# A change to a kernel

A Trainium2 kernel in raw Bass. Each change is traced through the code before it is run; then its result is given, and at the end why.

## The inputs

From the reference program:

~~~python
D_MODEL = 2048
BATCH = 1
SEQ = 128
DEPTH = 1
DEC_BATCH = 1
DEC_SEQ = 512
PAST_LEN = 128
GRID_W = 64
A_HEADS = 16
A_KV_HEADS = 4
A_GROUP = A_HEADS // A_KV_HEADS
A_HEAD_DIM = 64
A_WIDTH = A_HEADS * A_HEAD_DIM
A_KV_WIDTH = A_KV_HEADS * A_HEAD_DIM
WINDOW = 128
BLOCK = 128
ROPE_BASE = 10000.0
M_HEADS = 4
M_HEAD_DIM = 256
M_WIDTH = M_HEADS * M_HEAD_DIM
M_CHUNK = 64
EPS = 1e-6
NEG_INF = -1e30
SPLITS = (A_WIDTH, A_KV_WIDTH, A_KV_WIDTH, A_WIDTH,
          M_WIDTH, M_WIDTH, M_WIDTH, M_WIDTH, M_WIDTH, 4 * M_HEADS,
          D_MODEL, D_MODEL)
IN_WIDTH = sum(SPLITS)
kernel_name = 'hybrid_mlstm_swa_diffusion_step'
_drawn_inputs = setup_inputs
def setup_inputs(seed: int = 0) -> dict:
    key = jax.random.key(seed)
    ks = jax.random.split(key, 20)
    f32 = jnp.float32
    def nrm(k, shape, scale=1.0):
        return jax.random.normal(k, shape, f32) * scale
    H = M_HEADS
    forget_bias = jnp.linspace(3.0, 6.0, H, dtype=f32)
    zeros_h = jnp.zeros((H,), f32)
    b_gates = nrm(ks[13], (DEPTH, 4 * H), 0.01) + jnp.concatenate([zeros_h, forget_bias, zeros_h, forget_bias])[None, :]
    return {
        'x_prompt': nrm(ks[0], (BATCH, SEQ, D_MODEL)),
        'x_sample': nrm(ks[1], (DEC_BATCH, DEC_SEQ, D_MODEL)),
        'cache_k': nrm(ks[2], (DEC_BATCH, DEPTH, PAST_LEN, A_KV_HEADS, A_HEAD_DIM)),
        'cache_v': nrm(ks[3], (DEC_BATCH, DEPTH, PAST_LEN, A_KV_HEADS, A_HEAD_DIM)),
        'state_C': nrm(ks[4], (DEC_BATCH, DEPTH, 2, M_HEADS, M_HEAD_DIM, M_HEAD_DIM), 0.1),
        'state_n': nrm(ks[5], (DEC_BATCH, DEPTH, 2, M_HEADS, M_HEAD_DIM), 0.1),
        'state_m': nrm(ks[6], (DEC_BATCH, DEPTH, 2, M_HEADS)),
        'c': nrm(ks[7], (DEC_BATCH, D_MODEL)),
        'c_ctx': nrm(ks[8], (D_MODEL,)),
        'w_ada': nrm(ks[9], (DEPTH, D_MODEL, 3 * D_MODEL), 0.5 * D_MODEL ** -0.5),
        'b_ada': nrm(ks[10], (DEPTH, 3 * D_MODEL), 0.02),
        'norm_pre_w': 1.0 + nrm(ks[11], (DEPTH, D_MODEL), 0.02),
        'norm_post_w': 1.0 + nrm(ks[12], (DEPTH, D_MODEL), 0.02),
        'w_in': nrm(ks[14], (DEPTH, D_MODEL, IN_WIDTH), D_MODEL ** -0.5),
        'b_gates': b_gates,
        'mlstm_norm_w': 1.0 + nrm(ks[15], (DEPTH, M_WIDTH), 0.02),
        'attn_sink': nrm(ks[16], (DEPTH, A_HEADS), 0.5),
        'w_proj_a': nrm(ks[17], (DEPTH, M_WIDTH, D_MODEL), M_WIDTH ** -0.5),
        'w_proj_b': nrm(ks[18], (DEPTH, A_WIDTH, D_MODEL), A_WIDTH ** -0.5),
        'w_out': nrm(ks[19], (DEPTH, D_MODEL, D_MODEL), D_MODEL ** -0.5),
    }
def setup_inputs(seed=0):
    import zlib
    import numpy as np
    out = dict(_drawn_inputs(seed))
    spreads = {}
    factors = {'state_n': 4.036,
     'state_m': 2.704,
     'norm_post_w': 24.817,
     'mlstm_norm_w': 24.791,
     'attn_sink': 33.924,
     'cache_k': 5.813,
     'cache_v': 4.86}
    for name, (base, spread) in spreads.items():
        noise = np.random.default_rng([zlib.crc32(name.encode()), seed]).standard_normal(out[name].shape)
        drawn = base * np.exp(spread * noise) if base else spread * noise
        out[name] = __import__('jax').numpy.asarray(drawn.astype(out[name].dtype))
    for name, factor in factors.items():
        out[name] = (out[name] * factor).astype(out[name].dtype)
    return out
~~~

## The kernel

This version passes the check below. Parts that the changes do not touch are left out, as marked.

~~~python
from contextlib import ExitStack
import numpy as np
import concourse.bass as bass
from concourse import mybir
F32 = mybir.dt.float32
F32R = mybir.dt.float32r
ALU = mybir.AluOpType
ACT = mybir.ActivationFunctionType
AX_X = mybir.AxisListType.X
P = 128
D = 2048
KT = D // P
LAT, CTX = 512, 128
TOK = LAT + CTX
HALF_TOK = TOK // 2
NB = LAT // P
A_HEADS, KV_HEADS, HD = 16, 4, 64
M_HEADS, MD = 4, 256
EPS = 1e-6
NEG = -1e30
SCALE = HD ** -0.5
KSCALE = MD ** -0.5
COL_M = 2560
COL_SCAN = 7680
COL_MERGE = 7696
RB_K, RB_V, RB_Z = 8, 10, 12
# ... lines 27 to 42 stand in the diff
START = []
for _j in range(8):
    START += [("ada", _j, _q) for _q in range(8)]
    if _j >= 2:
        START.append(("tiles", _j - 2, 0))
START += [("tiles", 6, 0), ("tiles", 7, 0)]
N_START = len(START)
def start_at(kind, j, q=0):
    return START.index((kind, j, q))
START_PE = []
for _g, (_kind, _j, _q) in enumerate(START):
    if _kind == "ada":
        START_PE.append((_g, None))
        if _j >= 3 and _q in (1, 3):
# ... lines 57 to 90 left out
def shape_constants():
    t = np.zeros((P, C_END), np.float32)
    row, col = np.arange(P)[:, None], np.arange(P)[None, :]
    t[:, C_IDENT:C_IDENT + P] = row == col
    t[:, C_TRIF:C_TRIF + P] = np.where(row <= col, 0.0, NEG)
    t[:, C_TRIB:C_TRIB + P] = np.where(row >= col, 0.0, NEG)
    t[0:4, C_SEL:C_SEL + 2] = np.array([[1, 0], [0, 1], [1, 0], [0, 1]], np.float32)
    t[:, C_PERM:C_PERM + P] = np.where(col % 32 < 16, -1.0 * (row == col + 16), 1.0 * (row == col - 16))
    left, right, full = np.where(col >= row, 0.0, NEG), np.where(col <= row, 0.0, NEG), np.full((P, P), NEG)
    for i, (lo, hi) in enumerate(((full, right), (left, right), (left, full))):
        t[:, C_BAND + 512 * i:C_BAND + 512 * i + P] = lo
        t[:, C_BAND + 512 * i + 256:C_BAND + 512 * i + 384] = hi
# ... lines 103 to 123 left out
def hybrid_layer(nc, x_prompt, x_sample, cache_k, cache_v, state_C, state_n, state_m, c, c_ctx, w_ada, b_ada,
                 norm_pre_w, norm_post_w, w_in, b_gates, mlstm_norm_w, attn_sink, w_proj_a, w_proj_b, w_out,
                 constants, y_prompt, y_sample, new_k, new_v, new_C, new_n, new_m):
    proj = nc.dram_tensor("proj_dram", (RB_ALL * P, TOK), F32, kind="Internal").ap()
# ... lines 128 to 133 left out
    with ExitStack() as ctx:
# ... lines 135 to 138 left out
        bank = [ctx.enter_context(nc.psum_tensor(f"bank{i}", [P, 512], F32)) for i in range(8)]
        ab = bank[4:8]
        XH = sb("XH", [P, KT, TOK], F32R)
        XL = sb("XL", [P, KT, TOK], F32R)
# ... lines 143 to 147 left out
        WH = sb("WH", [P, 2, 1024], F32R)
        WL = sb("WL", [P, 2, 1024], F32R)
# ... lines 150 to 192 left out
        wide_h = XH[:, 12:16, :].rearrange("p k t -> p (k t)")
        wide_l = XL[:, 12:16, :].rearrange("p k t -> p (k t)")
        start_wh = [WH[:, 0, :], WH[:, 1, :], wide_h[:, 0:1024], wide_h[:, 1024:2048]] + [
# ... lines 196 to 203 left out
        XHP = XH[:, :, :].rearrange("p (i e) t -> p i e t", e=2)
        XLP = XL[:, :, :].rearrange("p (i e) t -> p i e t", e=2)
# ... lines 206 to 282 left out
        hi_done, lo_done, w_used = sem("hi_done"), sem("lo_done"), sem("w_used")
# ... lines 284 to 308 left out
        def xt_rows(k0, n):
            return XLF[:, k0:k0 + n, :] if k0 < 12 else XTG[:, k0 - 12:k0 - 12 + n, :]
        def w_slot(g):
            return g % 2 if g < 2 * T_PAIR else (g + 1) % 2
        def out_weights(n, q):
            if n == 3 and q >= 6:
                ks = slice(2 * q - 12, 2 * q - 10)
                return [x[:, ks, :].rearrange("p k t -> p (k t)")[:, 0:1024] for x in (XH, XL)]
            return [w[:, (q + 1) % 2, :] for w in (WH, WL)]
# ... lines 318 to 325 left out
        def _(sp):
# ... lines 327 to 361 left out
            def in_tile(t, i, col):
                for x in range(2):
                    g = 2 * t + x
                    slot = g % 4
                    if isinstance(i, int) and g + i < 4:
                        start_read(max(p for p in range(N_START) if p % START_RAW == slot))
                        lo = None
                    else:
                        lo = 2 * i + (g - 3)
                    w_half(lo, g, slot, w_in_v[:, 8 * x:8 * x + 8, bass.ds(col, P)])
            for t in range(T_PAIR):
                in_tile(t, 0, P * (t + 2))
            def pair_pieces(t, i, col, odd):
                for x in (0, 1, 2, 3) if t == T_PAIR else (3, 0, 1, 2):
                    n, e = x % 2, x // 2
                    g = 2 * t + x
                    src = w_in_v[:, e:KT:2, bass.ds(col + P * n, P)]
                    if x == 3 and odd:
                        sp.wait_ge(lo_done, 2 * i + (g - 7))
                        sp.dma_start(EX.rearrange("p (k n) -> p k n", k=8), src).then_inc(raw_ex, 16)
                    else:
                        if x == 0 and t > T_PAIR:
                            sp.wait_ge(s_ready, 2 * i + (2 * t - 2 * T_PAIR))
                        else:
                            sp.wait_ge(lo_done, 2 * i + (g - 7 if x == 3 and t > T_PAIR else g - 3))
                        sp.dma_start(RAW[:, x, :].rearrange("p (k n) -> p k n", k=8), src).then_inc(raw_in[x], 16)
            sp.wait_ge(start_lo, N_SPLIT)
            pair_pieces(T_PAIR, 0, P * (T_PAIR + 2), False)
            with sp.Fori(0, PAIRS // 2) as i:
                for b in range(2):
                    t = T_PAIR + 2 + 2 * b
                    pair_pieces(t, 4 * i, 4 * P * i + P * (t + 2), b == 0)
            def key_loads(g):
                sp.wait_ge(w_used, 2 * T_L1)
                sp.wait_ge(cols_done, 1)
                for i in range(2):
                    sp.wait_ge(tiles_spilled[i], 16)
                    sp.wait_ge(spilled[i], 16 * (RB_MQ // 2))
                if g:
                    sp.wait_ge(neg_max, 10 * g)
                rows = proj[HD * g + RB_K * P:HD * g + RB_K * P + HD, :]
                for e in range(2):
                    sp.dma_start(KK[HD * e:HD * e + HD, P:P + LAT], rows[:, 0:LAT]).then_inc(att_in, 16)
                sp.dma_start(QT, proj[256 * g:256 * g + 256, :].rearrange("(c p) t -> p c t", p=P)).then_inc(att_in, 16)
                for e in range(2):
                    sp.dma_start(KK[HD * e:HD * e + HD, 768:896], rows[:, LAT:TOK]).then_inc(att_in, 16)
                    sp.dma_start(CKG[:, HD * e:HD * e + HD], cache_k[0, 0, :, g, :]).then_inc(att_in, 16)
                sp.dma_start(VVT[0:HD, :], proj[HD * g + RB_V * P:HD * g + RB_V * P + HD, :]).then_inc(att_in, 16)
                sp.dma_start(SINK, attn_sink[0, 4 * g:4 * g + 4].partition_broadcast(P)).then_inc(att_in, 16)
            def value_loads(g):
                if g:
                    sp.wait_ge(o_psum, 10 * g)
                sp.dma_start(VA[:, 5, :], cache_v[0, 0, :, g, :]).then_inc(att_vz, 16)
                sp.wait_ge(yb_done, 10 * g + 1)
                sp.dma_start(ZT, proj[256 * g + RB_Z * P:256 * g + RB_Z * P + 256, :].rearrange("(c p) t -> p c t", p=P))\
                    .then_inc(att_vz, 16)
            def kv_stores(g):
                sp.wait_ge(kvo_ready, g + 1)
                sp.dma_start(new_k[0, 0, :, g, :], KO).then_inc(kv_out, 16)
                sp.dma_start(new_v[0, 0, :, g, :], VA[:, NB, :]).then_inc(kv_out, 16)
            for t in range(L1_TILES):
# ... lines 423 to 433 stand in the diff
                    sp.wait_ge(there, h + 1)
                    for cc in range(2):
                        sp.dma_start(new_C[0, 0, r, h, cc * P:(cc + 1) * P, :], CA[:, r, cc, 0:MD])\
                            .then_inc(ml_state_out, 16)
                        sp.dma_start(new_n[0, 0, r, h, cc * P:(cc + 1) * P].rearrange("(p o) -> p o", o=1),
                                     CA[:, r, cc, MD:MD + 1]).then_inc(ml_state_out, 16)
            def state_loads(h):
                sp.wait_ge(ml_state_out, 128 * h + 16)
                for r in range(2):
                    sp.dma_start(CA[:, r, :, 0:MD],
                                 state_C[0, 0, r, h, :, :].rearrange("(c p) v -> p c v", p=P)).then_inc(ml_sv, 16)
                    for cc in range(2):
                        sp.dma_start(CA[:, r, cc, MD:MD + 1],
                                     state_n[0, 0, r, h, cc * P:(cc + 1) * P].rearrange("(p o) -> p o", o=1))\
                            .then_inc(ml_sv, 16)
            def head_loads(h):
                sp.wait_ge(yb_done, 10 * KV_HEADS + 1)
                sp.wait_ge(kv_out, 32 * KV_HEADS + 16)
                for i in range(2):
                    sp.wait_ge(spilled[i], 16 * (T_L1 // 2))
# ... lines 454 to 459 left out
            for h in range(M_HEADS):
                for k in range(L2_TILES):
                    in_tile(T_L2 + L2_TILES * h + k, 0, COL_MERGE + P * (16 + L2_TILES * h + k))
# ... lines 463 to 472 left out
            def merge_half(i, k, x):
                g = 2 * (T_MERGE + k) + x
                w_half(4 * i + (g - 3), g, g % 4, (w_pa_v, w_pb_v)[x][:, :, bass.ds(P * k + 2 * P * i, P)])
            def out_piece(n, q):
                g = 2 * T_OUT + q
# ... lines 478 to 483 left out
            with sp.Fori(0, 7) as i:
# ... lines 485 to 493 left out
            with sp.Fori(1, 4) as n:
# ... lines 495 to 505 left out
        def _(pool):
# ... lines 507 to 513 left out
            def spill(t, i, row):
                pool.wait_ge(out_ready, i + (t + 1))
                pool.dma_start(proj[bass.ds(row * P, P), :], OUTS[:, t % 2, :]).then_inc(spilled[t % 2], 16)
# ... lines 517 to 535 left out
                pool.dma_start(proj[i * P:(i + 1) * P, :], OUTS[:, i, :]).then_inc(tiles_spilled[i], 16)
            pool.wait_ge(tiles_out, 3)
            pool.dma_start(proj[RB_SCAN * P:RB_SCAN * P + 16, :], SCN[0:16, :]).then_inc(scan_spilled, 16)
            pool.wait_ge(scan_spilled, 16)
            for r, tile in ((0, GI), (4, GF), (8, GI), (12, GF)):
                at = 32 * (r // 8)
                pool.dma_start(tile[at:at + 4, :], proj[RB_SCAN * P + r:RB_SCAN * P + r + 4, :]).then_inc(scan_in, 16)
            for t in range(T_PAIR):
                spill(t, 0, t + 2)
                if t == 2:
                    pool.wait_ge(scan_rows, 1)
                    for r in range(2):
                        at = 32 * r
                        end = TOK - 1 if r == 0 else LAT
                        pool.dma_start(rrow[4 * r:4 * r + 4, :], GF[at:at + 4, :]).then_inc(scan_stored, 16)
                        pool.dma_start(new_m[0, 0, r].rearrange("(p o) -> p o", o=1),
                                       GM[at:at + 4, end:end + 1]).then_inc(scan_stored, 16)
            def spill_pair(i, j):
                row = 4 * i + (T_PAIR + 2 * j + 2)
                pool.wait_ge(sums, 12 * i + (6 * j + 6))
                pool.dma_start(proj[bass.ds(row * P, P), :], OUTS[:, 0, :]).then_inc(spilled[0], 16)
                pool.wait_ge(out_ready, 4 * i + (T_PAIR + 2 * j + 2))
                pool.dma_start(proj[bass.ds(row * P + P, P), :], OUTS[:, 1, :]).then_inc(spilled[1], 16)
            spill_pair(0, 0)
            with pool.Fori(0, PAIRS // 2) as i:
                for j in (1, 2):
                    spill_pair(i, j)
            pool.wait_ge(w_used, 2 * T_L1)
            pool.wait_ge(scan_stored, 16 * 4)
            pool.wait_ge(cols_done, 1)
            pool.dma_start(AC, constants[:, C_PERM:C_END]).then_inc(aconst_in, 16)
            chain.link(nc.gpsimd.memset(KK[:, 0:P], 0.0))
            nc.gpsimd.memset(KK[:, P + LAT:2 * P + LAT], 0.0).then_inc(pads_zero, 1)
            for t in range(L1_TILES):
                if t == L1_TILES - 1:
                    pool.wait_ge(yb_done, 10 * KV_HEADS + 1)
                    pool.wait_ge(kv_out, 32 * KV_HEADS + 16)
                    nc.gpsimd.memset(VT[:, :, MD:MD + 1], 1.0).then_inc(ones_col, 1)
                spill(T_L1 + t, 0, RB_GA + t)
            def head_rows(rb, h):
                return proj[bass.ds(2 * P * h + rb * P, 2 * P), :].rearrange("(c p) t -> p c t", p=P)
            with pool.Fori(0, M_HEADS) as h:
                for k in range(L2_TILES):
                    if k == 2:
                        for i in range(2):
                            pool.wait_ge(spilled[i], 16 * (T_L2 // 2))
                        pool.wait_ge(ml_ub, h + 1)
                        pool.wait_ge(ml_kw, h + 1)
                        pool.dma_start(MK, head_rows(RB_MO, h)).then_inc(ml_gates_in, 16)
                        pool.dma_start(MVT, head_rows(RB_MZ, h)).then_inc(ml_gates_in, 16)
                        pool.wait_ge(ml_var, h + 1)
                        nc.gpsimd.tensor_tensor(MRS, MVAR[:, :, 1], HP[:, 0:1].to_broadcast([P, 5]),
                                                ALU.pow).then_inc(ml_rs, 1)
                    spill(T_L2 + k, L2_TILES * h, RB_GB + k + L2_TILES * h)
            pool.wait_ge(ml_ya, M_HEADS + 1)
            pool.wait_ge(spilled[0], 16 * ((T_MERGE + 1) // 2))
            pool.wait_ge(spilled[1], 16 * (T_MERGE // 2))
            def merge_gates(j, u):
                for gi, rb in ((0, RB_GA), (1, RB_GB)):
# ... lines 595 to 602 left out
            with pool.Fori(1, 8) as i:
# ... lines 604 to 609 left out
            for b in range(5):
                if b == 3:
                    pool.wait_ge(lo_done, 2 * T_END)
# ... lines 613 to 618 left out
        def _(act):
            def hi(i, per, gs):
                slot = gs % 4
                ex = RAW3_LESS if slot == 3 and gs >= 2 * T_L1 else 0
                act.wait_ge(raw_in[slot], 4 * per * i + (16 * (gs // 4 + 1) - ex))
                if isinstance(i, int) and per * i + gs < 2:
                    act.wait_ge(start_used, last_in(gs))
                elif gs == 2 * T_L1:
                    act.wait_ge(p_used, 6 * PAIRS)
                else:
                    act.wait_ge(w_used, per * i + (gs - 1))
                nc.scalar.activation(WH[:, w_slot(gs), :], RAW[:, slot, :], ACT.Copy).then_inc(hi_done, 1)
            def evac(i, t):
                act.wait_ge(w_used, 2 * i + (2 * t + 2))
# ... lines 633 to 636 left out
                for n in range(2):
                    ins = nc.scalar.activation(OUTS[:, t % 2, n * HALF_TOK:(n + 1) * HALF_TOK],
                                               bank[2 * (t % 2) + n][:, 0:HALF_TOK], ACT.Copy)
# ... lines 640 to 666 left out
            def high_u(k):
                act.wait_ge(u_done, k + 1)
                nc.scalar.activation(XH[:, k, :], xt_rows(k, 1)[:, 0, :], ACT.Copy).then_inc(u_hi, 1)
            def tiles_evac(i):
                act.wait_ge(tiles_done, i + 1)
                for n in range(2):
                    cs = slice(n * HALF_TOK, (n + 1) * HALF_TOK)
                    out, rows = (OUTS[:, i, cs], slice(0, P)) if i < 2 else (SCN[0:16, cs], slice(0, 16))
                    ins = nc.scalar.activation(out, bank[2 * i + n][rows, 0:HALF_TOK], ACT.Copy)
# ... lines 676 to 690 left out
            hi(0, 0, 0)
            for k in range(12, KT):
                modulate(k)
            hi(0, 0, 1)
# ... lines 695 to 699 left out
            for t in range(1, T_PAIR):
                hi(0, 0, 2 * t)
                evac(0, t - 1)
                hi(0, 0, 2 * t + 1)
# ... lines 704 to 712 left out
            def pair_hi(i, j, p):
                at = lambda n, k: 2 * n * i + (n * j + k)
                x = pair_slot(p)
                if p == PR_A11 or p == PR_A12:
                    act.wait_ge(raw_in[x], at(16, 16 * (T_PAIR // 2 + 1)))
# ... lines 718 to 721 left out
                if p == PR_A11 and isinstance(i, int) and j == 0:
                    act.wait_ge(w_used, 2 * T_PAIR - 1)
                elif p == PR_A12:
                    act.wait_ge(w_used, at(4, 2 * T_PAIR))
                else:
                    act.wait_ge(p_used, at(6, 0 if p == PR_A11 else p - 1))
                ins = nc.scalar.activation(WH[:, (j + p) % 2, :], pair_raw(j, p), ACT.Copy)
# ... lines 729 to 732 left out
            def pair_copy(i, j):
                at = lambda n, k: 2 * n * i + (n * j + k)
                act.wait_ge(p_used, at(6, PR_A11 + 1))
                act.wait_ge(spilled[0], at(16, 16 * (T_PAIR // 2)))
                nc.scalar.activation(OUTS[:, 0, 0:HALF_TOK], pair_bank(j, PR_A11)[:, 0:HALF_TOK],
                                     ACT.Copy).then_inc(snap, 1)
            def pair(i, j):
# ... lines 740 to 749 left out
                if isinstance(i, int) and j == PAIRS - 1:
                    hi(0, 0, 2 * T_L1)
# ... lines 752 to 756 left out
            evac(0, T_PAIR - 1)
            pair(0, 0)
            with act.Fori(0, PAIRS // 2 - 1) as i:
                for j in (1, 2):
                    pair(i, j)
            for j in (PAIRS - 2, PAIRS - 1):
# ... lines 763 to 767 left out
                nc.scalar.activation(SE, SE, ACT.Exp)
                for e in range(2):
                    ins = nc.scalar.activation(PR[:, par, e, 0:cols], PR[:, par, e, 0:cols], ACT.Exp,
                                               bias=NM[:, e:e + 1], accum_out=RSUM[:, e:e + 1])
                ins.then_inc(probs, 1)
            def copy_pt(kv, u):
                act.wait_ge(probs_t, 10 * kv + (u + 1))
                if u >= 1:
                    act.wait_ge(o_psum, 10 * kv + u)
                lo, cols = (P, 512) if u < 2 else (0, 512) if u < 8 else (0, P)
                for e in range(2):
                    ins = nc.scalar.activation(PT[:, e, lo:cols], ab[2 + e][:, lo:cols], ACT.Copy)
                ins.then_inc(probs_t_sb, 1)
            def z_sigmoid(kv):
# ... lines 782 to 795 stand in the diff
                    if u == -1:
                        z_sigmoid(kv)
                    if 0 <= u < 10:
                        soft(kv, u)
            with act.Fori(0, M_HEADS) as h:
                def decays():
                    act.wait_ge(ml_pre, h + 1)
                    for r in range(2):
                        for i in range(NB):
                            lo = p_at(r, i, i)
                            off = (p_at(r, i, i + 1), (i + 1) * P, LAT) if r == 0 else (p_at(r, i, 0), 0, i * P)
                            nc.scalar.activation(PM[r][:, lo:lo + P], PM[r][:, lo:lo + P], ACT.Exp, bias=COLH[:, i, r:r + 1])
                            if off[2] > off[1]:
                                nc.scalar.activation(PM[r][:, off[0]:off[0] + off[2] - off[1]], RB[:, r, off[1]:off[2]],
# ... lines 810 to 817 left out
                for r in range(4 * L2_TILES):
                    s, part = divmod(r, 2)
                    if part == 0:
                        hi(h, 2 * L2_TILES, 2 * T_L2 + s + 1)
                        if s % 2 == 0:
                            evac(L2_TILES * h, T_L2 + s // 2 - 1)
# ... lines 824 to 830 left out
            def high_y(ks, done):
                for k in ks:
                    nc.scalar.activation(XH[:, k, :], Y[:, k, :], ACT.Copy).then_inc(done, 1)
            act.wait_ge(ml_ya, M_HEADS + 1)
            act.wait_ge(w_used, 2 * T_MERGE - 1)
            high_y(range(8), y_hi)
            evac(0, T_MERGE - 1)
            hi(0, 0, 2 * T_MERGE + 1)
            act.wait_ge(w_used, 2 * T_MERGE)
# ... lines 840 to 843 left out
            with act.Fori(0, 7) as i:
                for u in range(2):
                    sigmoids(i, u)
                    hi(i, 4, 2 * (T_MERGE + u) + 2)
                    hi(i, 4, 2 * (T_MERGE + u) + 3)
            sigmoids(7, 0)
            hi(7, 4, 2 * T_MERGE + 2)
            hi(7, 4, 2 * T_MERGE + 3)
            sigmoids(7, 1)
            hi(0, 0, 2 * T_OUT)
            act.wait_ge(merged, 8 + 1)
            act.wait_ge(w_used, 2 * T_OUT - 1)
            high_y(range(8), m_hi)
            hi(0, 0, 2 * T_OUT + 1)
            act.wait_ge(merged, 16 + 1)
            act.wait_ge(w_used, 2 * T_OUT)
# ... lines 860 to 869 left out
            for q in range(1, 8):
                hi(0, 0, 2 * T_OUT + 1 + q)
            act.wait_ge(m_lo, KT)
            for n in range(3):
                for b in range(5):
                    out_square(n, b)
                for q in range(8 if n < 2 else 3):
                    hi(0, 0, 2 * T_OUT + 9 + 8 * n + q)
            for q in LAST_PIECES:
                if q < 6:
                    hi(0, 0, 2 * T_OUT + 24 + q)
                else:
                    act.wait_ge(raw_in[q % 4], 16 * ((2 * T_OUT + 24 + q) // 4 + 1) - (RAW3_LESS if q % 4 == 3 else 0))
                    act.wait_ge(w_used, 2 * T_OUT + 24 + q - 5)
# ... lines 884 to 887 left out
        def _(dve):
            chain = Chain(dve, dve_chain)
            V = nc.vector
            def lo(i, per, gs):
                dve.wait_ge(hi_done, per * i + (gs + 1))
                V.tensor_tensor(WL[:, w_slot(gs), :], RAW[:, gs % 4, :], WH[:, w_slot(gs), :].bitcast(F32),
# ... lines 894 to 938 left out
            def low_u(k):
                dve.wait_ge(u_hi, k + 1)
                V.tensor_tensor(XL[:, k, :], xt_rows(k, 1)[:, 0, :], XH[:, k, :].bitcast(F32),
# ... lines 942 to 963 left out
            for k in range(12, KT):
                dve.wait_ge(u_done, k + 1)
                dve.wait_ge(start_used, WIDE_FREE)
                V.tensor_copy(XH[:, k, :], xt_rows(k, 1)[:, 0, :]).then_inc(u_hi, 1)
# ... lines 968 to 979 left out
            def scans(r):
                at = slice(32 * r, 32 * r + 4)
                for c0, c1 in ((0, LAT), (LAT, TOK)):
                    cs = slice(c0, c1) if r == 0 else slice(c1 - 1, c0 - 1 if c0 else None, -1)
                    first = M0R[at, :] if c0 == 0 else 0.0
                    V.tensor_tensor_scan(GB[at, cs], GT[at, cs], GT[at, cs], 0.0, ALU.add, ALU.bypass)
                    chain.link(V.tensor_tensor_scan(GM[at, cs], GT[at, cs], GI[at, cs], first, ALU.add, ALU.max))
# ... lines 987 to 993 left out
            def block_of_u(out, e, h, c):
                cs, ts = slice(4 * c, 4 * c + 4), slice(h * HALF_TOK, (h + 1) * HALF_TOK)
# ... lines 996 to 1010 left out
            def t4_raw(c):
# ... lines 1012 to 1014 left out
                V.tensor_tensor(th[3], XHP[:, cs, 1, 0:HALF_TOK].bitcast(F32), TH[1][:, cs, :].bitcast(F32),
                                ALU.subtract)
                chain.link(V.tensor_tensor(tl[3], XLP[:, cs, 1, 0:HALF_TOK].bitcast(F32), TL[1][:, cs, :].bitcast(F32),
# ... lines 1018 to 1050 left out
            def pair_lo(i, j, p):
                at = lambda n, k: 2 * n * i + (n * j + k)
                if p == PR_A22:
                    dve.wait_ge(hi_done, at(4, 2 * T_PAIR + 4))
# ... lines 1055 to 1057 left out
                V.tensor_tensor(WL[:, w, :], pair_raw(j, p), WH[:, w, :].bitcast(F32), ALU.subtract)\
                    .then_inc(p_lo if p < PR_S3 else lo_done, 2 if p == PR_S3 else 1)
            def s1(i, j):
                at = lambda n, k: 2 * n * i + (n * j + k)
                dve.wait_ge(raw_in[1], at(16, 16 * (T_PAIR // 2 + 1)))
                if j % 2:
                    dve.wait_ge(raw_ex, 16 * i + 16 * (j // 2 + 1))
                else:
                    dve.wait_ge(raw_in[3], 16 * i + 16 * (T_PAIR // 2 + j // 2 + 1))
# ... lines 1067 to 1081 left out
            def add(i, j, out, x, p, before, done, n=1):
                at = lambda n, k: 2 * n * i + (n * j + k)
                cols = lambda o, h: OUTS[:, o, h * HALF_TOK:(h + 1) * HALF_TOK]
                if before:
                    dve.wait_ge(sums, at(6, before))
                if p == PR_A22:
                    dve.wait_ge(w_used, at(4, 2 * T_PAIR + 4))
                else:
                    dve.wait_ge(p_used, at(6, p + 1))
                V.tensor_tensor(cols(*out), pair_bank(j, p)[:, 0:HALF_TOK], cols(*x), ALU.add).then_inc(done, n)
# ... lines 1092 to 1096 left out
            def sums_b(i, j):
                at = lambda n, k: 2 * n * i + (n * j + k)
                dve.wait_ge(spilled[1], at(16, 16 * (T_PAIR // 2)))
# ... lines 1100 to 1106 left out
            def pair(i, j):
# ... lines 1108 to 1132 left out
                if isinstance(i, int) and j == PAIRS - 1:
                    lo(0, 0, 2 * T_L1)
# ... lines 1135 to 1141 left out
            with dve.Fori(0, PAIRS // 2 - 1) as i:
                for j in (1, 2):
                    pair(i, j)
            for j in (PAIRS - 2, PAIRS - 1):
# ... lines 1146 to 1185 left out
                dve.wait_ge(probs, 10 * kv + (u + 1))
                chain.link(V.tensor_tensor(RDEN[u % 2], RSUM, SE, ALU.add))
                chain.link(V.reciprocal(RDEN[u % 2], RDEN[u % 2]))
            def normalise(kv, u):
                dve.wait_ge(o_psum, 10 * kv + (u + 1))
                if u >= 1:
                    dve.wait_ge(ot_psum, 10 * kv + u)
                for e in range(2):
                    ins = V.tensor_scalar(OB[:, HD * e:HD * e + HD], ab[2][:, HD * e:HD * e + HD],
                                          RDEN[u % 2][:, e:e + 1], None, ALU.mult)
                ins.then_inc(o_ready, 1)
            def gated(kv, u):
                n, pair = u // 2, u % 2
# ... lines 1199 to 1206 stand in the diff
                    if u == -2:
                        prepare(kv)
                    if 0 <= u < 10:
# ... lines 1210 to 1216 stand in the diff
                        normalise(kv, u - 1)
                    if 0 <= u < 10:
                        denominators(kv, u)
            dve.wait_ge(m0_in, 16)
            with dve.Fori(0, M_HEADS) as h:
                chain.enter(h, PER_HEAD)
                def small():
                    dve.wait_ge(ml_ya, h + 1)
                    for q in range(4):
                        V.tensor_copy(COLH[:, :, q:q + 1], COLS[:, :, bass.ds(h + 32 * q, 1)])
                    V.tensor_copy(M0H[:, :], M0B[:, :, h])
                    V.tensor_copy(MNH[:, :], VC[:, bass.ds(2 * h + 80, 2)])
                def token_major():
# ... lines 1230 to 1287 left out
                for r in range(4 * L2_TILES):
                    s, part = divmod(r, 2)
# ... lines 1290 to 1341 left out
                    if part:
                        lo(h, 2 * L2_TILES, 2 * T_L2 + s + 1)
                chain.leave(M_HEADS)
            def low_y(ks, high, done):
                for k in ks:
                    dve.wait_ge(high, k + 1)
                    V.tensor_tensor(XL[:, k, :], Y[:, k, :], XH[:, k, :].bitcast(F32), ALU.subtract).then_inc(done, 1)
            low_y(range(8), y_hi, y_lo)
            lo(0, 0, 2 * T_MERGE + 1)
            low_y(range(8, KT), y_hi, y_lo)
            def merge(i, u):
                dve.wait_ge(merged, 2 * i + u + 1)
                dve.wait_ge(w_used, 4 * i + (2 * (T_MERGE + u) + 2))
                dve.wait_ge(sig_done, 2 * i + (u + 1))
                for gi in range(2):
                    for n in range(2):
                        cs = slice(n * HALF_TOK, (n + 1) * HALF_TOK)
                        ins = V.tensor_tensor(MT[:, gi, cs], bank[4 * u + 2 * gi + n][:, 0:HALF_TOK],
# ... lines 1360 to 1374 left out
            with dve.Fori(0, 7) as i:
                chain.enter(i, 2)
                for u in range(2):
                    lo(i, 4, 2 * (T_MERGE + u) + 2)
                    merge(i, u)
                    gada_step(i, 2 * u)
                    lo(i, 4, 2 * (T_MERGE + u) + 3)
                    gada_step(i, 2 * u + 1)
                chain.leave(7)
            lo(7, 4, 2 * T_MERGE + 2)
            merge(7, 0)
            lo(7, 4, 2 * T_MERGE + 3)
            gada_step(7, 0)
            gada_step(7, 1)
            lo(0, 0, 2 * T_OUT)
            low_y(range(8), m_hi, m_lo)
            merge(7, 1)
            lo(0, 0, 2 * T_OUT + 1)
            gada_step(7, 2)
            gada_step(7, 3)
            lo(0, 0, 2 * T_OUT + 2)
            low_y(range(8, KT), m_hi, m_lo)
            dve.wait_ge(m_lo, KT)
            def out_copy(n, b):
                if n < 3:
                    dve.wait_ge(w_used, 2 * T_OUT + 8 * n + 8)
# ... lines 1401 to 1419 left out
            for q in range(2, 9):
                if q > 2:
                    lo(0, 0, 2 * T_OUT + q)
# ... lines 1423 to 1425 left out
            for n in range(3):
                for b in range(5):
                    out_copy(n, b)
                for q in range(8 if n < 2 else 3):
                    lo(0, 0, 2 * T_OUT + 9 + 8 * n + q)
            for m, q in enumerate(LAST_PIECES):
                dve.wait_ge(hi_done, 2 * T_OUT + 28 + m + 1)
                wh, wl = out_weights(3, q)
                V.tensor_tensor(wl, RAW[:, q % 4, :], wh.bitcast(F32), ALU.subtract).then_inc(lo_done, 1)
# ... lines 1435 to 1440 left out
        def _(pe):
# ... lines 1442 to 1482 left out
            def start_tiles(g, m, k):
# ... lines 1484 to 1487 left out
                wh, wl = start_wh[start_w(g)], start_wl[start_w(g)]
# ... lines 1489 to 1492 left out
                for i in range(3):
                    cs = slice(384 * k + P * i, 384 * k + P * i + P)
                    for wi, (w, x) in enumerate(((wh, XH), (wh, XL), (wl, XH))):
                        for n in range(2):
                            ins = pe.matmul(bank[2 * i + n][:, 0:HALF_TOK], w[:, cs],
                                            x[:, kt, n * HALF_TOK:(n + 1) * HALF_TOK],
# ... lines 1499 to 1504 left out
            for g, part in START_PE:
                kind, j, q = START[g]
                if kind == "ada":
                    mod_piece(g, j, q)
                    if g in XT_PE:
                        transposed_x(XT_PE[g])
                    if q == 3 and j:
                        mod_columns(j - 1)
                else:
                    start_tiles(g, j, part)
            def high_products(banks, wslot, k0, ks, first):
                wh = WH[:, wslot, :].rearrange("p (k n) -> p k n", k=8)
                for k in ks:
                    for wi, x in enumerate((XH, XL)):
                        for n in range(2):
# ... lines 1520 to 1525 stand in the diff
                    for n in range(2):
                        ins = pe.matmul(banks[n][:, 0:HALF_TOK], wl[:, k, :],
                                        XH[:, k0 + k, n * HALF_TOK:(n + 1) * HALF_TOK],
                                        start=False, stop=(last and k == 7))
                return ins
            def product(banks, wslot, k0, done, first, last, k_wait=None):
                pe.wait_ge(hi_done, done)
                for k in range(8):
                    if k_wait is not None:
                        pe.wait_ge(k_wait, k0 + k + 1)
                    high_products(banks, wslot, k0, (k,), first)
                pe.wait_ge(lo_done, done)
                return low_products(banks, wslot, k0, last)
            def half(i2, i, t, x, k_wait=None):
# ... lines 1540 to 1545 left out
                ins.then_inc(w_used, 1)
            for t in range(T_PAIR):
# ... lines 1548 to 1554 left out
            b11, b21, b22 = ([a[:, :, e, h * HALF_TOK:(h + 1) * HALF_TOK] for a in (XHP, XLP)]
                             for e, h in ((0, 0), (1, 0), (1, 1)))
            t1, t2, t3, t4 = zip(TH, TL)
            def pair_product(i, j, p):
# ... lines 1559 to 1561 left out
                out = pair_bank(j, p)[:, 0:HALF_TOK]
# ... lines 1563 to 1573 left out
                if p == PR_A22:
                    pe.wait_ge(sums, at(6, 1))
                    pe.wait_ge(hi_done, at(4, 2 * T_PAIR + 4))
# ... lines 1577 to 1580 left out
                wh, wl = (w[:, (j + p) % 2, :].rearrange("p (k n) -> p k n", k=8) for w in (WH, WL))
                for k in range(8):
                    pe.matmul(out, wh[:, k, :], bh[:, k, :], start=(k == 0), stop=False)
                    pe.matmul(out, wh[:, k, :], bl[:, k, :], start=False, stop=False)
                if p < PR_S3:
                    pe.wait_ge(p_lo, at(4, p + 1))
                else:
                    pe.wait_ge(lo_done, at(4, 2 * T_PAIR + p - 2))
                for k in range(8):
                    ins = pe.matmul(out, wl[:, k, :], bh[:, k, :], start=False, stop=(k == 7))
                if p == PR_A22:
                    ins.then_inc(w_used, 4)
# ... lines 1593 to 1596 left out
            with pe.Fori(0, PAIRS // 2) as i:
# ... lines 1598 to 1601 left out
            def prepare(kv):
                pe.wait_ge(aconst_in, 16)
                pe.wait_ge(out_ready, T_L1)
# ... lines 1605 to 1639 left out
                    for j, _ in key_blocks(u):
                        ins = transpose(ab[2 + e][:, j * P:(j + 1) * P], PR[:, u % 2, e, j * P:(j + 1) * P])
                ins.then_inc(probs_t, 1)
            def attend(kv, u):
                pe.wait_ge(probs_t_sb, 10 * kv + (u + 1))
                if u == 0:
                    pe.wait_ge(att_vz, 32 * kv + 32)
                blocks = key_blocks(u)
                for e in range(2):
                    for m, (j, vb) in enumerate(blocks):
                        ins = pe.matmul(ab[2][:, HD * e:HD * e + HD], PT[:, e, j * P:(j + 1) * P], VA[:, vb, :],
                                        start=(m == 0), stop=(m == len(blocks) - 1))
                ins.then_inc(o_psum, 1)
# ... lines 1653 to 1660 stand in the diff
                    if u == -2:
                        prepare(kv)
                    if 0 <= u < 10:
                        scores(kv, u)
                    if 1 <= u < 11:
                        probs_transposed(kv, u - 1)
                if part == 0:
# ... lines 1668 to 1685 stand in the diff
            with pe.Fori(0, M_HEADS) as h:
                def token_major():
                    pe.wait_ge(ml_kv, 32 * h + 32)
                    pe.wait_ge(yb_done, 10 * KV_HEADS + 1)
                    pe.wait_ge(ml_ya, h + 1)
                    for b in range(5):
                        for cc in range(2):
                            transpose(ab[b // 2][:, MD * (b % 2) + P * cc:MD * (b % 2) + P * (cc + 1)],
                                      MVT[:, cc, b * P:(b + 1) * P])
                    for cc in range(2):
                        ins = transpose(ab[2][:, MD + P * cc:MD + P * (cc + 1)], MK[:, cc, LAT:TOK])
                    ins.then_inc(ml_vt, 1)
                def key_query(bk, kcols, qcols, n):
# ... lines 1699 to 1716 left out
                for r in range(4 * L2_TILES):
                    s, part = divmod(r, 2)
# ... lines 1719 to 1750 left out
                    t, x = T_L2 + s // 2, s % 2
                    banks, w = bank[2 * (t % 2):2 * (t % 2) + 2], w_slot(2 * t + x)
                    if part == 0:
                        if x == 0:
                            pe.wait_ge(out_ready, L2_TILES * h + (t - 1))
                        pe.wait_ge(hi_done, 2 * L2_TILES * h + (2 * t + x + 1))
                        high_products(banks, w, 8 * x, range(0, 6), x == 0)
                    else:
                        high_products(banks, w, 8 * x, range(6, 8), x == 0)
# ... lines 1760 to 1762 left out
                        pe.wait_ge(lo_done, 2 * L2_TILES * h + (2 * t + x + 1))
                        low_products(banks, w, 8 * x, x == 1).then_inc(w_used, 1)
            pe.wait_ge(ml_ya, M_HEADS + 1)
            def merge_tile(i, u, k_wait):
                if k_wait is None:
                    pe.wait_ge(merged, 2 * i + u)
                for x in range(2):
                    b0 = 4 * u + 2 * x
                    product(bank[b0:b0 + 2], 1 - x, 8 * x, 4 * i + (2 * (T_MERGE + u) + x + 1), True, True, k_wait).then_inc(w_used, 1)
            merge_tile(0, 0, y_lo)
            pe.wait_ge(out_ready, T_MERGE)
            merge_tile(0, 1, y_lo)
            with pe.Fori(1, 8) as i:
                for u in range(2):
                    merge_tile(i, u, None)
            def out_products(n, q, b, first, last):
                wh, wl = (w.rearrange("p (k n) -> p k n", k=2) for w in out_weights(n, q))
                for k in range(2):
# ... lines 1781 to 1783 left out
                    for wi, (x, w) in enumerate(((XH, wh), (XH, wl), (XL, wh))):
                        ins = pe.matmul(bank[(5 * n + b) % 8][:, :], x[:, kt, b * P:(b + 1) * P], w[:, k, :],
                                        start=(first and k == 0 and wi == 0), stop=(last and k == 1 and wi == 2))
# ... lines 1787 to 1800 left out
            for n in range(4):
                for q in range(8 if n < 3 else 4):
                    pe.wait_ge(lo_done, 2 * T_OUT + 8 * n + q + 1)
# ... lines 1804 to 1807 left out
                    ins.then_inc(w_used, 1)
# ... lines 1809 to 1814 left out
            for b in range(5):
                for m, q in enumerate(LAST_PIECES):
                    if b == 0:
                        pe.wait_ge(lo_done, 2 * T_OUT + 28 + m + 1)
# ... lines 1819 to 1845 left out
~~~

## The check

Each version is built for the chip and then run in the instruction-level simulator with its race detector on. The run must end, and the outputs must be finite and agree with the reference within bounds. A version can fail by a data race, a semaphore race, a deadlock, NaN or inf, wrong values, a read of memory that it has not written, or a refusal by the build. The simulator fills memory that was never written with NaN and refuses most reads of bytes that still belong to an earlier tile. The race detector takes semaphore waits and drains, with what follows from them, as order. Queue order serves between TensorE's matmuls and transposes, except in the row-tile case below; on another engine it does not order a compute instruction's write after an earlier compute instruction's read, whatever the distance. It also counts as data races, when nothing orders them, two engines on one PSUM bank and 32-partition quadrant, reads included; two matmuls from different row tiles of one tiling mode into one bank and quadrant; and two Pool instructions in which different Q7 cores both read or both write the same 16 partitions, the cores being counted from each operand's start partition. A wait on an engine's compute instruction covers its earlier compute instructions. Most reads of SBUF or PSUM bytes last written under another tensor's name are refused, padding included.

## Change 1, to the kernel above

~~~diff
--- before.py
+++ after.py
@@ -27,16 +27,16 @@
 RB_MQ, RB_MK, RB_MV, RB_MO, RB_MZ = 20, 28, 36, 44, 52
 RB_SCAN, RB_GA, RB_GB = 60, 61, 77
 RB_ALL = 93
-T_PAIR, T_L1, T_L2, T_MERGE, T_OUT, T_END = 4, 58, 74, 90, 106, 122
+T_PAIR, T_L1, T_L2, T_MERGE, T_OUT, T_END = 4, 62, 74, 90, 106, 122
 PAIRS = (T_L1 - T_PAIR) // 2
 RAW3_LESS = 16 * (PAIRS // 2)
-L1_TILES, L2_TILES = 16, 4
-def quarter_of(kv):
-    return 7 + 14 * kv
+L1_TILES, L2_TILES = 12, 4
+def third_of(kv):
+    return 11 + 16 * kv
 def units(r):
-    return [(kv, r - quarter_of(kv)) for kv in range(KV_HEADS) if -2 <= r - quarter_of(kv) <= 11]
+    return [(kv, r - third_of(kv)) for kv in range(KV_HEADS) if -2 <= r - third_of(kv) <= 11]
 def after_half(r):
-    return (r + 9) // 2
+    return (r + 13) // 3
 GATES_AT = [(), (0,), (1,), (2,), (3,), (4, 5), (6, 7), ()]
 LAST_PIECES = (4, 6, 7, 5)
 START_RAW = 11
@@ -423,11 +423,11 @@
                 in_tile(T_L1 + t, 0, COL_MERGE + P * t)
                 for s in (2 * t, 2 * t + 1):
                     for g in range(KV_HEADS):
-                        if s == (3 if g == 0 else after_half(quarter_of(g) - 5)):
+                        if s == (3 if g == 0 else after_half(third_of(g) - 5)):
                             key_loads(g)
-                        if s == (3 if g == 0 else after_half(quarter_of(g) - 3)):
+                        if s == (3 if g == 0 else after_half(third_of(g) - 3)):
                             value_loads(g)
-                        if s == after_half(quarter_of(g)):
+                        if s == min(after_half(third_of(g)), 2 * L1_TILES - 1):
                             kv_stores(g)
             def states_out(h):
                 for r, there in enumerate((ml_upd, ml_cbd)):
@@ -782,14 +782,14 @@
                 act.wait_ge(att_vz, 32 * kv + 32)
                 act.wait_ge(yb_done, 10 * kv + 1)
                 nc.scalar.activation(EZ, ZT.rearrange("p c t -> p (c t)"), ACT.Sigmoid).then_inc(ez_done, 1)
-            for r in range(4 * L1_TILES):
-                s, part = divmod(r, 2)
+            for r in range(6 * L1_TILES):
+                s, part = divmod(r, 3)
                 t = T_L1 + s // 2
-                if part == 0:
-                    hi(0, 0, 2 * T_L1 + s + 1)
                 for kv, u in units(r):
                     if 1 <= u < 11:
                         copy_pt(kv, u - 1)
+                if part == 1:
+                    hi(0, 0, 2 * T_L1 + s + 1)
                 if part == 0 and s % 2 == 0 and s:
                     evac(0, t - 1)
                 for kv, u in units(r):
@@ -1199,8 +1199,8 @@
                 dve.wait_ge(ot_psum, 10 * kv + (u + 1))
                 V.tensor_tensor(Y[:, 2 * kv + (8 + pair), n * P:(n + 1) * P], ab[3][:, 0:P],
                                 ZT[:, pair, n * P:(n + 1) * P], ALU.mult).then_inc(yb_done, 1)
-            for r in range(4 * L1_TILES):
-                s, part = divmod(r, 2)
+            for r in range(6 * L1_TILES):
+                s, part = divmod(r, 3)
                 for kv, u in units(r):
                     if 2 <= u < 12:
                         gated(kv, u - 2)
@@ -1210,7 +1210,7 @@
                         row_max(kv, u)
                     if u == 1:
                         z_gate(kv)
-                if part == 0:
+                if part == 1:
                     lo(0, 0, 2 * T_L1 + s + 1)
                 for kv, u in units(r):
                     if 1 <= u < 11:
@@ -1520,6 +1520,13 @@
                             pe.matmul(banks[n][:, 0:HALF_TOK], wh[:, k, :],
                                       x[:, k0 + k, n * HALF_TOK:(n + 1) * HALF_TOK],
                                       start=(first and k == 0 and wi == 0), stop=False)
+            def high_steps(banks, wslot, k0, steps, first):
+                wh = WH[:, wslot, :].rearrange("p (k n) -> p k n", k=8)
+                for step in steps:
+                    k, x = step // 2, (XH, XL)[step % 2]
+                    for n in range(2):
+                        pe.matmul(banks[n][:, 0:HALF_TOK], wh[:, k, :], x[:, k0 + k, n * HALF_TOK:(n + 1) * HALF_TOK],
+                                  start=(first and step == 0), stop=False)
             def low_products(banks, wslot, k0, last, ks=range(8)):
                 wl = WL[:, wslot, :].rearrange("p (k n) -> p k n", k=8)
                 for k in ks:
@@ -1653,8 +1660,8 @@
             def out_transposed(kv, u):
                 pe.wait_ge(o_ready, 10 * kv + (u + 1))
                 transpose(ab[3][:, 0:P], OB).then_inc(ot_psum, 1)
-            for r in range(4 * L1_TILES):
-                s, part = divmod(r, 2)
+            for r in range(6 * L1_TILES):
+                s, part = divmod(r, 3)
                 t, x = T_L1 + s // 2, s % 2
                 banks = bank[2 * (t % 2):2 * (t % 2) + 2]
                 for kv, u in units(r):
@@ -1668,18 +1675,18 @@
                     if x == 0:
                         pe.wait_ge(out_ready, t - 1)
                     pe.wait_ge(hi_done, 2 * t + x + 1)
-                    high_products(banks, 1 - x, 8 * x, range(0, 4), x == 0)
-                else:
-                    high_products(banks, 1 - x, 8 * x, range(6, 8), x == 0)
+                if part < 2:
+                    high_steps(banks, 1 - x, 8 * x, range(8 * part, 8 * part + 5), x == 0)
+                else:
                     pe.wait_ge(lo_done, 2 * t + x + 1)
-                    low_products(banks, 1 - x, 8 * x, x == 1, range(0, 4))
+                    low_products(banks, 1 - x, 8 * x, x == 1, range(0, 5))
                 for kv, u in units(r):
                     if 1 <= u < 11:
                         attend(kv, u - 1)
-                if part == 0:
-                    high_products(banks, 1 - x, 8 * x, range(4, 6), x == 0)
-                else:
-                    low_products(banks, 1 - x, 8 * x, x == 1, range(4, 8)).then_inc(w_used, 1)
+                if part < 2:
+                    high_steps(banks, 1 - x, 8 * x, range(8 * part + 5, 8 * part + 8), x == 0)
+                else:
+                    low_products(banks, 1 - x, 8 * x, x == 1, range(5, 8)).then_inc(w_used, 1)
                 for kv, u in units(r):
                     if 1 <= u < 11:
                         out_transposed(kv, u - 1)
~~~

### Trace

1. The hunks in order:
 - Constants: `T_L1` 58 to 62, `L1_TILES` 16 to 12. Through them `PAIRS`, `RAW3_LESS` and the tiles that the pair and L1 phases cover change. `quarter_of` becomes `third_of`, and `after_half` changes.
 - SP: the slots s for `key_loads`, `value_loads` and `kv_stores`.
 - ACT: 6*L1_TILES rounds, `hi` moves to part 1 after `copy_pt`.
 - DVE: the same rounds, `lo` at part 1.
 - PE: new `high_steps`. The round loop has three parts per half tile, with high products in parts 0 and 1 and low products in part 2. This touches banks 0..3, WH, WL, hi_done, lo_done and w_used.

2. Counts. PAIRS = (62-4)//2 = 29, where it was 27. SP issues one pair and then Fori(0, 14) with two each: 29. Pool does the same. ACT and DVE do pair(0,0), then 13*2, then j = 27 and 28: 29. RAW3_LESS = 16*14 = 224, and EX serves the b==0 pair of each of 14 trips, so 14 pieces skip slot 3. T_L1 + L1_TILES = 74 = T_L2. Each pair adds 4 to w_used, so 2*T_L1 = 124 is reached. The counts agree.

3. Does `high_steps` cover each product once? Part 0 has steps 0..4 then 5..7, part 1 has 8..12 then 13..15. k = step//2 runs 0..7, each with XH and XL. `start=(first and step == 0)` touches each of the two banks once. By the Trainium skill's PSUM page the first matmul clears the bank's bits and later ones accumulate, which holds here. Low products run over k 0..4, then 5..7, with stop at k == 7 for x == 1. Closed.

4. Could the rounds deadlock? Step s on PE part 0 waits hi_done 2t+x+1, and ACT issues that hi at r = 3(s-1)+1. That hi waits for w_used 2*T_L1+s-1, given at r = 3(s-1)-1. PE part 2 of step s waits on a lo issued at r = 3(s-1)+1. All are earlier rounds. At s = 23 the hi is piece 2*T_L2, as the next phase expects. Closed.

5. Attention units: third_of = 11, 27, 43, 59. Each unit spans r-2..r+11, so 9..22, 25..38, 41..54, 57..70, within 72 rounds and without overlap. PE transposes probabilities in round r before the `attend` that waits for ACT's copy, and ACT copies first. Closed.

6. SP ordering. `key_loads(1)` is at s = (22+13)//3 = 11, behind pieces up to 11. Piece 11 waits for lo of piece 7, at r = 19, and neg_max 10 comes at r = 20; prepare(1) is at r = 25. `value_loads(1)` is at s = 12, behind piece 13, which waits for lo of piece 9 at r = 25. The value is needed by z_sigmoid at r = 26. On DVE at r = 25 `prepare(1)` precedes that lo; its loads are the key loads already issued at s = 11. So this is one round of slack, yet no cycle in the printed lines. For g = 3, both loads fall at s = 22 and 23 behind piece 23, which needs lo of piece 19 at r = 55; prepare(3) is at r = 57. `kv_stores(3)` at min(24, 23) = 23 is issued. Closed.

7. Which columns do the four moved tiles compute? The pair source is `4 * P * i + P * (t + 2)` plus `P * n`. The last trip has i = 13. At b = 0, t = 6, the start is 128*(52+8) = 7680, with tiles at 7680 and 7808. At b = 1, t = 8, the start is 7936, with tiles at 7936 and 8064. COL_SCAN = 7680 and COL_MERGE = 7696. So these tiles read scan columns and gate columns shifted by 16. With T_L1 = 58 the last pair (i = 12, t = 8) ended at block 59, exactly below 7680. The pair phase never jumps over the 16 scan columns.

8. Where do they go? `row = 4 * i + (T_PAIR + 2 * j + 2)`: i = 13, j = 1 gives rows 60 and 61; j = 2 gives 62 and 63. Row 60 is RB_SCAN, row 61 is RB_GA. So the scan block is overwritten, and GA blocks 0..2 receive wrong data first. The L1 phase then runs `in_tile(T_L1 + t, 0, COL_MERGE + P * t)` and `spill(T_L1 + t, 0, RB_GA + t)` for t in 0..11, which rewrites 61..72 with the right data.

9. Is there a DRAM race between those two writes of rows 61..63? Tile 59's spill (row 61) is counted on spilled[1]; `sums_b` of the last pair waits for it, and the L1 spill follows out_ready beyond that pair. For rows 62 and 63 order would come through the OUTS reuse wait in `evac`, which stands in left-out lines. The reads of the scan rows were counted in scan_in, and the pool waits for scan_rows before later spills. No printed line establishes a race. Whether `rrow` lies in block 60 is in left-out lines.

10. Who writes GA blocks 12..15, rows 73..76? Start tiles write rows 0 and 1, `spill(t, 0, t + 2)` rows 2..5, pairs rows 6..63, L1 rows 61..72, and L2 `RB_GB + k + L2_TILES * h` rows 77..92. Nothing writes rows 73..76. Formerly t = 12..15 of L1 did so.

11. Are they read? `merge_gates` loops `for gi, rb in ((0, RB_GA), (1, RB_GB))`, and the merge phase runs 16 tiles (i 0..7, u 0..1). The load's row expression is left out, but the blocks GA 61..76 and GB 77..92 are exactly 16 each, one per merge tile. So merge tiles 12..15 would load rows 73..76 of proj, an Internal tensor whose bytes there were never written. The simulator has NaN in them. If nothing stopped them at the load, the sigmoid and the `merge` product would take those NaN into Y and the outputs.

12. Weighing. The round restructuring closes in every printed place. The fault is the move of four tiles into the pair phase: columns 7680..8191 are computed and stored at rows 60..63, and gate rows 73..76 stay unwritten. This happens on every schedule. No earlier stop shows in the printed lines. The forecast is a read of never-written DRAM in the merge phase, with NaN as its visible form; a pure value mismatch could only be second, since the NaN is met first.

Verdict before the run: it reads memory that it has not written, or goes out of bounds (chance of passing: 3 in 100).

### Result

The version produced NaN or inf.

~~~text
NonfiniteError: proj_dram has 81920 nan elements, 100%
~~~

## Trying a fix

Trace steps 10 and 11 hold: the message's 81920 elements are P * TOK = 128 * 640, one complete unwritten `proj` gate block, first likely row 73. Steps 7 and 8 give the slip: the last pair trip must serve GA 0..3, the L1 tiles GA 4..15.

~~~diff
--- before.py
+++ after.py
@@ -388,8 +388,10 @@
             sp.wait_ge(start_lo, N_SPLIT)
             pair_pieces(T_PAIR, 0, P * (T_PAIR + 2), False)
-            with sp.Fori(0, PAIRS // 2) as i:
+            with sp.Fori(0, PAIRS // 2 - 1) as i:
                 for b in range(2):
                     t = T_PAIR + 2 + 2 * b
                     pair_pieces(t, 4 * i, 4 * P * i + P * (t + 2), b == 0)
+            for b in range(2):
+                pair_pieces(T_PAIR + 2 + 2 * b, 4 * (PAIRS // 2 - 1), COL_MERGE + 2 * P * b, b == 0)
             def key_loads(g):
                 sp.wait_ge(w_used, 2 * T_L1)
@@ -421,5 +423,5 @@
                 sp.dma_start(new_v[0, 0, :, g, :], VA[:, NB, :]).then_inc(kv_out, 16)
             for t in range(L1_TILES):
-                in_tile(T_L1 + t, 0, COL_MERGE + P * t)
+                in_tile(T_L1 + t, 0, COL_MERGE + P * (t + 16 - L1_TILES))
                 for s in (2 * t, 2 * t + 1):
                     for g in range(KV_HEADS):
@@ -551,6 +553,6 @@
                         pool.dma_start(new_m[0, 0, r].rearrange("(p o) -> p o", o=1),
                                        GM[at:at + 4, end:end + 1]).then_inc(scan_stored, 16)
-            def spill_pair(i, j):
-                row = 4 * i + (T_PAIR + 2 * j + 2)
+            def spill_pair(i, j, skip=0):
+                row = 4 * i + (T_PAIR + 2 * j + 2 + skip)
                 pool.wait_ge(sums, 12 * i + (6 * j + 6))
                 pool.dma_start(proj[bass.ds(row * P, P), :], OUTS[:, 0, :]).then_inc(spilled[0], 16)
@@ -558,7 +560,9 @@
                 pool.dma_start(proj[bass.ds(row * P + P, P), :], OUTS[:, 1, :]).then_inc(spilled[1], 16)
             spill_pair(0, 0)
-            with pool.Fori(0, PAIRS // 2) as i:
+            with pool.Fori(0, PAIRS // 2 - 1) as i:
                 for j in (1, 2):
                     spill_pair(i, j)
+            for j in (1, 2):
+                spill_pair(PAIRS // 2 - 1, j, RB_GA - RB_SCAN)
             pool.wait_ge(w_used, 2 * T_L1)
             pool.wait_ge(scan_stored, 16 * 4)
@@ -572,5 +576,5 @@
                     pool.wait_ge(kv_out, 32 * KV_HEADS + 16)
                     nc.gpsimd.memset(VT[:, :, MD:MD + 1], 1.0).then_inc(ones_col, 1)
-                spill(T_L1 + t, 0, RB_GA + t)
+                spill(T_L1 + t, 0, RB_GA + 16 - L1_TILES + t)
             def head_rows(rb, h):
                 return proj[bass.ds(2 * P * h + rb * P, 2 * P), :].rearrange("(c p) t -> p c t", p=P)
~~~

The last pair trip now reads columns 7696 to 8207 and stores rows 61..64; L1 covers rows 65..76, so every gate block is written once and row 60 survives. Semaphore counts do not change, since the peeled trip issues the same transfers. The remaining risk is a fault hidden by the NaN: the new round timing against left-out waits, or wait thresholds in those lines that assume the old split. Chance of passing: 82 in 100.

The patched version passed the check.

The run confirms that every gate block is now written before it is read and that the values agree; the patched version was not run on a chip. It cures the fault and adds no wait. It gives up nothing of the change beyond the last trip of two loops, now unrolled in `sp` and `pool`. That trip is fixed at four moved tiles, while `16 - L1_TILES` would follow another split. No hunk was tested alone.

## Why change 1 failed

The rule comes from the check: memory never written holds NaN, so every `proj` row block that a later phase loads needs a writer. In the kernel before the change the pairs ended at row 59, below the scan block, and sixteen L1 tiles filled rows 61 to 76, so one linear row and column formula served the pairs. On a chip, by the code, four gate blocks would hold whatever the DRAM contained (not run).

The trace in hindsight. Steps 10 and 11 decided it, on the layout that steps 7 and 8 worked out. Step 12 ranked the outcome as a "read of never-written DRAM in the merge phase, with NaN as its visible form"; the check reported the NaN itself, so the result was non-finite data. Step 11 rested on a left-out row expression, which the message supports. The other effect, columns from 7680 stored over row 60, is absent from the patched version, whose last pairs go to rows 61 to 64. No run shows whether that overwrite alone would have changed a result: the printed lines copy the scan rows out of row 60 before the pair phase, and any later read of it would stand in left-out lines. The closures of steps 3 to 6 agree with its pass, since it keeps the three-part rounds. Step 9's question about two writers of rows 61 to 63 is not settled by that pass, because in the patched version each of those rows has one.

To carry over. When a change moves tiles between phases that share one linear column and row formula, list the rows each phase writes against those later read, and check whether the formula must jump over a gap such as the 16 scan columns.
